# A change to a kernel

A Trainium2 kernel in raw Bass. Each change is traced through the code before it is run; then its result is given, and at the end why.

## The inputs

From the reference program:

~~~python
D_MODEL = 1024
BATCH = 1
SEQ = 512
DEPTH = 2
N_MIXERS = 2
N_RET_LAYERS = (DEPTH + 1) // 2
N_DIFF_LAYERS = DEPTH // 2
RMS_EPS = 1e-6
RET_HEADS = 4
RET_DK = D_MODEL // RET_HEADS
RET_DV = 2 * RET_DK
RET_CHUNK = 128
ROPE_BASE = 10000.0
RET_IN = 2 * RET_HEADS * RET_DK + 2 * RET_HEADS * RET_DV
DIFF_HEADS = 8
DIFF_DH = D_MODEL // (2 * DIFF_HEADS)
DIFF_DV = 2 * DIFF_DH
DIFF_IN = 4 * DIFF_HEADS * DIFF_DH + DIFF_HEADS * DIFF_DV
Q_BLOCK = 128
NEG_BIG = -1e30
REL_BUCKETS = 32
REL_MAX_EXACT = REL_BUCKETS // 2
REL_MAX_DIST = 128
D_FF = -(-8 * D_MODEL // (3 * 256)) * 256
kernel_name = "hybrid_retention_diffattn_sandwich"
_drawn_inputs = setup_inputs
def setup_inputs(seed: int = 0) -> dict:
    key = jax.random.key(seed)
    ks = jax.random.split(key, 12)
    f32 = jnp.float32
    nrm = jax.random.normal
    return {
        "x": nrm(ks[0], (BATCH, SEQ, D_MODEL), f32),
        "norm_gains": 1.0 + 0.05 * nrm(ks[1], (DEPTH, 4, D_MODEL), f32),
        "ret_w_in": nrm(ks[2], (N_RET_LAYERS, D_MODEL, RET_IN), f32) * D_MODEL ** -0.5,
        "ret_w_out": nrm(ks[3], (N_RET_LAYERS, RET_HEADS * RET_DV, D_MODEL), f32)
                     * (RET_HEADS * RET_DV) ** -0.5,
        "diff_w_in": nrm(ks[4], (N_DIFF_LAYERS, D_MODEL, DIFF_IN), f32) * D_MODEL ** -0.5,
        "diff_w_out": nrm(ks[5], (N_DIFF_LAYERS, DIFF_HEADS * DIFF_DV, D_MODEL), f32)
                      * (DIFF_HEADS * DIFF_DV) ** -0.5,
        "diff_lambda": 0.1 * nrm(ks[6], (N_DIFF_LAYERS, 4, DIFF_DH), f32),
        "diff_subln": 1.0 + 0.05 * nrm(ks[7], (N_DIFF_LAYERS, DIFF_DV), f32),
        "rel_bias_table": 0.5 * nrm(ks[8], (REL_BUCKETS, DIFF_HEADS), f32),
        "ffn_w_gate": nrm(ks[9], (DEPTH, D_MODEL, D_FF), f32) * D_MODEL ** -0.5,
        "ffn_w_up": nrm(ks[10], (DEPTH, D_MODEL, D_FF), f32) * D_MODEL ** -0.5,
        "ffn_w_down": nrm(ks[11], (DEPTH, D_FF, D_MODEL), f32) * D_FF ** -0.5,
    }
def setup_inputs(seed=0):
    import zlib
    import numpy as np
    out = dict(_drawn_inputs(seed))
    spreads = {}
    factors = {}
    for name, (base, spread) in spreads.items():
        noise = np.random.default_rng([zlib.crc32(name.encode()), seed]).standard_normal(out[name].shape)
        drawn = base * np.exp(spread * noise) if base else spread * noise
        out[name] = __import__('jax').numpy.asarray(drawn.astype(out[name].dtype))
    for name, factor in factors.items():
        out[name] = (out[name] * factor).astype(out[name].dtype)
    return out
~~~

## The kernel

This version passes the check below. Parts that the changes do not touch are left out, as marked.

~~~python
from contextlib import ExitStack
import concourse.bass as bass
import numpy as np
from concourse import mybir
F32 = mybir.dt.float32
F32R = mybir.dt.float32r
BF16 = mybir.dt.bfloat16
ACT = mybir.ActivationFunctionType
ALU = mybir.AluOpType
AX_X = mybir.AxisListType.X
P = 128
S = 512
D = 1024
ST = S // P
KT = D // P
EPS = 1e-6
BANK = 512
RET_HEADS = 4
RET_DK = D // RET_HEADS
RET_DV = 2 * RET_DK
DIFF_HEADS = 8
DIFF_DH = D // (2 * DIFF_HEADS)
DIFF_DV = 2 * DIFF_DH
GROUP = 2
GROUPS = DIFF_HEADS // GROUP
# ... lines 26 to 30 left out
UNIT = 2048
HALF = UNIT // 2
PACKED = S + 384 + P + 256
RET_OFF = {3: 0, 2: 512, 0: 896, 1: 1024}
OFF = {1: 0, 3: 256, 2: 768, 0: 1152}
RET_N = 6
RETO_U = RET_N * RET_HEADS
RETO_N = RET_HEADS * RET_DV // (2 * P)
FFN_N = FT // 2
GU_U = [RETO_U + RETO_N, 0]
DN_U = [GU_U[0] + 2 * FFN_N, 0]
DIFF_U = DN_U[0] + FFN_N
DIFF_N = 4
DIFFO_U = DIFF_U + DIFF_N * GROUPS
DIFFO_N = KT // 2
GU_U[1] = DIFFO_U + DIFFO_N
DN_U[1] = GU_U[1] + 2 * FFN_N
CLOSERS = [(RETO_U, RETO_N), (DN_U[0], FFN_N), (DIFFO_U, DIFFO_N), (DN_U[1], FFN_N)]
CLOSER_BASE = [sum(n for _, n in CLOSERS[:c]) for c in range(4)]
PRIME = 2
def build(nc, A, out):
    bias_rows = nc.dram_tensor("bias_rows", (DIFF_HEADS, 640), F32, kind="Internal").ap()
    bias_tiles = nc.dram_tensor("bias_tiles", (DIFF_HEADS, P, S), F32, kind="Internal").ap()
    with ExitStack() as ctx:
# ... lines 55 to 62 left out
        w_hi = [sb(f"w_hi{i}", [P, UNIT], F32R) for i in range(2)]
# ... lines 64 to 74 left out
        rel = sb("rel", [BUCKETS + 1, DIFF_HEADS])
        stat = [sb(f"stat{j}", [P, 33]) for j in range(GROUP)]
# ... lines 77 to 89 left out
        with ExitStack() as ffn:
            hidden = sb("hidden", [P, FT, S], within=ffn)
            sil = sb("sil", [P, 2, S], within=ffn)
            spare_hi = sb("spare_hi", [P, UNIT], F32R, ffn)
            spare_lo = sb("spare_lo", [P, UNIT], F32R, ffn)
            act_hi = [sb(f"act_hi{i}", [P, 2, S], F32R, ffn) for i in range(3)]
            act_lo = [sb(f"act_lo{i}", [P, 2, S], F32R, ffn) for i in range(3)]
        with ExitStack() as diff:
            oT = sb("oT", [P, KT, S], within=diff)
            q_hi = sb("q_hi", [P, GROUP, S], F32R, diff)
            q_lo = sb("q_lo", [P, GROUP, S], F32R, diff)
            k_hi = sb("k_hi", [P, GROUP, S], F32R, diff)
            k_lo = sb("k_lo", [P, GROUP, S], F32R, diff)
            v_parts = sb("v_parts", [P, ST, GROUP, 2, DIFF_DV], F32R, diff)
            o_n = [sb(f"o_n{j}", [P, ST, P], within=diff) for j in range(GROUP)]
            nbias = [sb(f"nbias{j}", [P, S], within=diff) for j in range(GROUP)]
            sb("under_spare", [P, 2 * UNIT], within=diff)
# ... lines 107 to 112 stand in the diff
            return ps[:, b * BANK:(b + n) * BANK]
        def scores(t, i):
# ... lines 115 to 122 stand in the diff
        w_split = sem("w_split")
        w_used = sem("w_used")
        w_pool = sem("w_pool")
        a_hi_made = sem("a_hi_made")
        a_split = sem("a_split")
# ... lines 128 to 135 left out
        nbias_in = [sem(f"nbias_in{j}") for j in range(GROUP)]
# ... lines 137 to 185 left out
        v_hi_made = sem("v_hi_made")
        v_split = sem("v_split")
        qk_mm = sem("qk_mm")
        shared_bank = sem("shared_bank")
        inputs_seen = sem("inputs_seen")
        lg_made = sem("lg_made")
# ... lines 192 to 205 left out
        o_normed = sem("o_normed")
        o_turned = sem("o_turned")
        oT_made = sem("oT_made")
# ... lines 209 to 212 left out
        gate_w = [A["ffn_w_gate"][l].rearrange("(k p) n -> p k n", p=P) for l in range(2)]
        up_w = [A["ffn_w_up"][l].rearrange("(k p) n -> p k n", p=P) for l in range(2)]
        close_w = [w.rearrange("(k p) n -> p k n", p=P) for w in (
            A["ret_w_out"][0], A["ffn_w_down"][0], A["diff_w_out"][0], A["ffn_w_down"][1])]
# ... lines 217 to 226 stand in the diff
            return bass.AP(tensor=src.tensor, offset=src.offset, ap=[[0, P], [1, n]])
        def weight_parts(slot):
            return (w_hi[slot][:], w_lo[slot][:]) if slot < 2 else (spare_hi[:], spare_lo[:])
        def last_slots(c):
            a, b = (CLOSERS[c][0] + CLOSERS[c][1] - 1) % 2, (CLOSERS[c][0] + CLOSERS[c][1]) % 2
            return (b, 2, a, b) if c == 1 else (2, b, a, 2)
        def closing_steps(c, step, eng):
            n = CLOSERS[c][1]
# ... lines 235 to 244 left out
        def _(sp):
            def load(u, slot, src, free=True):
                if free:
                    sp.wait_ge(w_split, u - 1 + PRIME)
                k, n = src.shape[1], src.shape[2]
                dst = raw[slot][:, 0:k * n].rearrange("p (k n) -> p k n", k=k)
                sp.dma_start(dst, src).then_inc(raw_in[slot], 16)
            def decay_of(h):
                sp.dma_start(decay[:], A["decay"][:, bass.ds(h * PACKED, PACKED)]).then_inc(decay_in, 16)
            def ret_columns(first, h, n, j=None):
                tiles = slice(0, KT) if j is None else slice(4 * j, 4 * j + 4)
                return ret_in_w[:, tiles, bass.ds(h * n + first, n)]
# ... lines 257 to 272 left out
            sp.wait_ge(w_split, PRIME)
# ... lines 274 to 279 left out
            def closing(c):
                u0, n = CLOSERS[c]
                def step(i, par):
                    load(u0 + i, (u0 + par) % 2, close_w[c][:, bass.ds(2 * i, 2), :])
                load(u0, u0 % 2, close_w[c][:, 0:2, :])
                gain = A["norm_gains"][c // 2]
                sp.wait_ge(pre_scaled, ST * (c + 1))
                if c:
                    sp.wait_ge(post_scaled, ST * c)
                else:
                    sp.wait_ge(qk_split, 2 * RET_HEADS)
                sp.dma_start(g_post[:], spread(gain[2 * (c % 2) + 1], D)).then_inc(gpost_in, 16)
                if c < 3:
                    nxt = A["norm_gains"][(c + 1) // 2][2 * ((c + 1) % 2)]
                    sp.dma_start(g_pre[:], spread(nxt, D)).then_inc(gpre_in, 16)
                def but_first(i, par):
                    if not (isinstance(i, int) and i == 0):
                        step(i, par)
                closing_steps(c, but_first, sp)
                for i in range(n - 3, n):
                    step(i, i)
# ... lines 301 to 305 left out
            s0, s1 = DIFF_U % 2, (DIFF_U + 1) % 2
# ... lines 307 to 312 left out
            def bias_tile(head, j):
                src = bias_tiles[bass.ds(head, 1)].rearrange("a p s -> (a p) s")
                sp.dma_start(nbias[j][:], src).then_inc(nbias_in[j], 16)
# ... lines 316 to 323 left out
            with sp.Fori(0, GROUPS - 1) as g:
# ... lines 325 to 327 left out
                for j in range(GROUP):
                    sp.wait_ge(lg_made, 16 * g + 8 * j + 8)
# ... lines 330 to 339 left out
        def _(pool):
# ... lines 341 to 343 left out
            def rsqrt(mean_sq, ms_sem, ms_n, out_ap, done, cols):
                nc.gpsimd.tensor_tensor(out_ap, mean_sq, eps[:, 0:cols], ALU.add).then_inc(ms_sem, 1)
                pool.wait_ge(ms_sem, ms_n)
                nc.gpsimd.tensor_tensor(out_ap, out_ap, expo[:, 0:cols], ALU.pow).then_inc(done, 1)
# ... lines 348 to 353 left out
            def boundary(c):
                post(c, 0)
                post(c, 1)
                if c == 3:
                    post(c, 2)
                    post(c, 3)
                    return
                pre(c + 1, 0)
                pre(c + 1, 1)
                post(c, 2)
                u = CLOSERS[c][0] + CLOSERS[c][1] + 1
                high, low = weight_parts(last_slots(c)[3])
                pool.wait_ge(w_hi_made, u + 1)
                nc.gpsimd.tensor_tensor(low[:, 0:HALF], raw[u % 2][:, 0:HALF], high[:, 0:HALF].bitcast(F32),
                                        ALU.subtract).then_inc(w_pool, 1)
                pre(c + 1, 2)
                post(c, 3)
                pre(c + 1, 3)
# ... lines 372 to 395 left out
        def _(act):
# ... lines 397 to 401 left out
            def prep(u, slot, high=None, used=None, size=UNIT):
                act.wait_ge(w_used, (u - 1 if used is None else used) + PRIME)
                act.wait_ge(raw_in[slot], 8 * (u - slot) + 16)
                high = w_hi[slot][:] if high is None else high
                nc.scalar.activation(high, raw[slot][:, 0:size], ACT.Copy).then_inc(w_hi_made, 1)
            def mean_square(src, col, done, before):
# ... lines 408 to 412 left out
                nc.scalar.activation(junk[:, 0:n], src, ACT.Square, scale=n ** -0.5, accum_out=ssq[:, col:col + 1]).then_inc(done, 1)
# ... lines 414 to 422 left out
            def pre_high(c, t):
                act.wait_ge(pre_turned, ST * c + t + 1)
                nc.scalar.activation(h_hi[:, :, t * P:(t + 1) * P],
                                     turned_rows(c, t), ACT.Copy).then_inc(h_hi_made, 1)
            def post_square(c, t):
                if t < ST - 1:
                    act.wait_ge(row_done, (ST - 1) * c + t + 1)
                else:
                    act.wait_ge(w_used, CLOSERS[c][0] + CLOSERS[c][1] + PRIME)
# ... lines 432 to 434 left out
                mean_square(bank(2 * t, 2), t, post_ssq, before)
            def boundary(c):
                nxt = CLOSERS[c][0] + CLOSERS[c][1]
                if c == 3:
                    for t in range(ST):
                        post_square(c, t)
                    return
                slots = last_slots(c)
                post_square(c, 0)
                post_square(c, 1)
                pre_square(c + 1, 0)
                pre_square(c + 1, 1)
                prep(nxt, nxt % 2, weight_parts(slots[2])[0], used=nxt - 2)
                pre_high(c + 1, 0)
                post_square(c, 2)
                pre_high(c + 1, 1)
                prep(nxt + 1, (nxt + 1) % 2, weight_parts(slots[3])[0], used=nxt - 1)
                pre_square(c + 1, 2)
                post_square(c, 3)
                pre_square(c + 1, 3)
                pre_high(c + 1, 2)
# ... lines 456 to 462 stand in the diff
                    prep(u0 + i + 1, (u0 + par + 1) % 2)
                    a_high(c, i + 1, (u0 + par + 1) % 2)
                closing_steps(c, step, act)
                slots = last_slots(c)
                a_high(c, n - 2, 2)
                prep(u0 + n - 2, (u0 + n) % 2, weight_parts(slots[0])[0], used=u0 + n - 4 if slots[0] == 2 else None)
                prep(u0 + n - 1, (u0 + n - 1) % 2, weight_parts(slots[1])[0], used=u0 + n - 3)
                a_high(c, n - 1, (u0 + n) % 2)
                boundary(c)
            def gate_up(l):
                def step(i, first=False, last=False):
                    u = GU_U[l] + 2 * i
                    if first:
                        prep(u + 2, u % 2, used=u)
                    else:
                        prep(u + 1, (GU_U[l] + 1) % 2)
                    act.wait_ge(w_used, u + 1 + PRIME)
                    act.wait_ge(hid_made, 1 + FFN_N * l + i)
                    nc.scalar.activation(sil[:], bank(0, 2).rearrange("p (a s) -> p a s", a=2), ACT.Silu)\
                        .then_inc(sil_made, 1)
                    if not first:
                        prep(u + 2, GU_U[l] % 2)
                    if last:
                        a_high(2 * l + 1, 0, (u + 2) % 2)
                step(0, first=True)
                with act.Fori(1, FFN_N - 1) as i:
                    step(i)
                step(FFN_N - 1, last=True)
# ... lines 491 to 493 left out
            prep(0, 0)
# ... lines 495 to 503 left out
            act.dma_start(bias_rows, tmp[0:DIFF_HEADS, 1, 0:640]).then_inc(bias_stored, 16)
# ... lines 505 to 507 left out
            def ret_head(h, last=False):
                u = 1 + RET_N * h
                for j in range(2):
                    prep(u + 1 + j, j)
                    act.wait_ge(rot_made, 2 * h + 1 + j)
                    nc.scalar.activation(qk_hi[:, 2 * j:2 * j + 2, :], tmp[:, 0, :].rearrange("p (a s) -> p a s", a=2),
                                         ACT.Copy).then_inc(qk_hi_made, 1)
                prep(u + 3, 0)
                for t in range(ST):
                    if t < ST - 1:
                        act.wait_ge(rv_row, (ST - 1) * h + t + 1)
                    else:
                        act.wait_ge(w_used, u + 3 + PRIME)
                    nc.scalar.activation(rv_hi[:, t, :], bank(4 + t), ACT.Copy).then_inc(rv_hi_made, 1)
                prep(u + 4, 1)
                act.wait_ge(inner_made, h + 1)
                nc.scalar.activation(in_hi[:], tmp[:].rearrange("p a d -> p (a d)")[:, 0:PACKED],
                                     ACT.Copy).then_inc(inner_hi_made, 1)
                prep(u + 5, 0)
                for t in range(ST):
                    act.wait_ge(ret_mm, ST * h + t + 1)
                    mean_square(bank(t), 8 + t, ret_ssq, [(ret_ssq, ST * h + t)] if t else [])
                if last:
                    a_high(0, 0, RETO_U % 2)
                for t in range(ST):
                    if t < ST - 1:
                        act.wait_ge(gate_row, (ST - 1) * h + t + 1)
                    else:
                        act.wait_ge(w_used, u + 5 + PRIME)
                    nc.scalar.activation(gated[:, t, :], bank(4 + t), ACT.Silu).then_inc(gate_made, 1)
                if not last:
                    prep(u + 6, 1)
                for t in range(ST):
                    act.wait_ge(y_turned, ST * h + t + 1)
                    nc.scalar.activation(yT[:, bass.ds(4 * h, 4), t * P:(t + 1) * P],
                                         bank(t).rearrange("p (a s) -> p a s", a=4), ACT.Copy).then_inc(yT_made, 1)
            with act.Fori(0, RET_HEADS - 1) as h:
                ret_head(h)
            ret_head(RET_HEADS - 1, last=True)
            closing(0)
            gate_up(0)
            closing(1)
            def q_high(j, b):
# ... lines 551 to 558 stand in the diff
                    e = lg[j][:, i, OFF[t]:OFF[t] + (t + 1) * P]
                    nc.scalar.activation(e, e, ACT.Exp, bias=stat[j][:, 4 * i + t:4 * i + t + 1], scale=-1.0,
                                         accum_out=stat[j][:, 8 + 4 * i + t:9 + 4 * i + t]).then_inc(exp_made, 1)
            def aT_high(head):
                act.wait_ge(a_turned, head + 1)
                nc.scalar.activation(aT_hi[:], turned_maps, ACT.Copy).then_inc(aT_hi_made, 1)
# ... lines 565 to 567 left out
            def oT_copy(head, j, b):
                act.wait_ge(o_turned, head + 1)
                nc.scalar.activation(oT[:, bass.ds(head, 1), :].rearrange("p a s -> p (a s)"), bank(b), ACT.Copy,
                                     scale=subg[:, 1:2]).then_inc(oT_made, 1)
            s0, s1 = DIFF_U % 2, (DIFF_U + 1) % 2
            def prep_v(u, used):
                prep(u, s0, spare_hi[:, 0:HALF], used, HALF)
                prep(u + 1, s1, spare_hi[:, HALF:UNIT], used, HALF)
            act.wait_ge(w_used, DIFF_U + 1 + PRIME)
            for j in range(GROUP):
                q_high(j, j)
            prep_v(DIFF_U + 2, DIFF_U + 1)
            act.wait_ge(w_used, DIFF_U + 2 + PRIME)
            for j in range(GROUP):
                k_high(j, 2 + j)
            with act.Fori(0, GROUPS - 1) as g:
                u = DIFF_U + 2 + DIFF_N * g
                head = 2 * g
                prep(u + 2, s0, used=u)
                exps(head, 0)
                prep(u + 3, s1, used=u)
                act.wait_ge(v_half, g + 1)
                v_high(0)
                act.wait_ge(w_used, u + 2 + PRIME)
                v_high(1)
                exps(head + 1, 1)
# ... lines 594 to 596 left out
                act.wait_ge(w_used, u + 3 + PRIME)
# ... lines 598 to 600 left out
                prep_v(u + 4, u + 2)
                act.wait_ge(k_tile, g + 1)
                k_high(0, k_bank[0])
                o_square(head + 1, 1)
# ... lines 605 to 627 stand in the diff
        def _(dve):
            nc.vector.memset(rel[BUCKETS:BUCKETS + 1, :], MASKED).then_inc(set_up, 1)
            dve.sem_inc(w_split, PRIME)
            dve.sem_inc(w_used, PRIME)
            dve.sem_inc(hid_made, 1)
            dve.sem_inc(yT_made, ST)
            dve.sem_inc(oT_made, 1)
            def low(out_ap, whole, high, done):
                nc.vector.tensor_tensor(out_ap, whole, high.bitcast(F32), ALU.subtract).then_inc(done, 1)
            def prep(u, slot, place=None):
                high, rest = weight_parts(slot if place is None else place)
                dve.wait_ge(w_hi_made, u + 1)
                low(rest, raw[slot][:], high, w_split)
# ... lines 641 to 652 left out
            def pre_low(c, t):
                dve.wait_ge(h_hi_made, ST * c + t + 1)
                low(h_lo[:, :, t * P:(t + 1) * P], turned_rows(c, t),
                    h_hi[:, :, t * P:(t + 1) * P], h_split)
            def post_scale(c, t):
# ... lines 658 to 664 left out
                nc.vector.scalar_tensor_tensor(out=tmp[:, POST_PLACE[t], :], in0=bank(2 * t, 2),
# ... lines 666 to 671 left out
            def boundary(c):
                for t in range(2 if c < 3 else ST):
                    post_scale(c, t)
                    post_add(c, t)
                if c == 3:
                    return
                nxt = CLOSERS[c][0] + CLOSERS[c][1]
                slots = last_slots(c)
                pre_scale(c + 1, 0)
                pre_scale(c + 1, 1)
                prep(nxt, nxt % 2, slots[2])
                pre_low(c + 1, 0)
                post_scale(c, 2)
                pre_low(c + 1, 1)
                post_add(c, 2)
                dve.wait_ge(w_hi_made, nxt + 2)
                dve.wait_ge(w_pool, c + 1)
                high, rest = weight_parts(slots[3])
                low(rest[:, HALF:UNIT], raw[(nxt + 1) % 2][:, HALF:UNIT], high[:, HALF:UNIT], w_split)
                post_scale(c, 3)
                post_add(c, 3)
                pre_scale(c + 1, 2)
                pre_scale(c + 1, 3)
                pre_low(c + 1, 2)
                pre_low(c + 1, 3)
# ... lines 697 to 703 stand in the diff
                    prep(u0 + i + 1, (u0 + par + 1) % 2)
                    a_low(c, i + 1, (u0 + par + 1) % 2)
                closing_steps(c, step, dve)
                slots = last_slots(c)
                a_low(c, n - 2, 2)
                prep(u0 + n - 2, (u0 + n) % 2, slots[0])
                prep(u0 + n - 1, (u0 + n - 1) % 2, slots[1])
                a_low(c, n - 1, (u0 + n) % 2)
                boundary(c)
            def gate_up(l):
                def step(i, first=False, last=False):
                    u = GU_U[l] + 2 * i
                    if not first:
                        prep(u + 1, (GU_U[l] + 1) % 2)
                    prep(u + 2, GU_U[l] % 2)
                    if last:
                        a_low(2 * l + 1, 0, (u + 2) % 2)
                    dve.wait_ge(sil_made, FFN_N * l + i + 1)
                    dve.wait_ge(w_used, u + 2 + PRIME)
                    nc.vector.tensor_tensor(hidden[:, bass.ds(2 * i, 2), :], sil[:],
                                            bank(2, 2).rearrange("p (a s) -> p a s", a=2), ALU.mult)\
                        .then_inc(hid_made, 1)
                step(0, first=True)
                with dve.Fori(1, FFN_N - 1) as i:
                    step(i)
                step(FFN_N - 1, last=True)
# ... lines 730 to 732 left out
            prep(0, 0)
# ... lines 734 to 738 left out
            nc.vector.tensor_copy(tmp[0:DIFF_HEADS, 1, 0:640], ps[0:DIFF_HEADS, 6 * BANK:6 * BANK + 640]).then_inc(bias_cp, 1)
# ... lines 740 to 755 left out
            def ret_head(h, last=False):
# ... lines 757 to 759 left out
                for j in range(2):
                    prep(u + 1 + j, j)
                    dve.wait_ge(w_used, u + 1 + j + PRIME)
# ... lines 763 to 775 left out
                for t in range(ST):
                    dve.wait_ge(rv_hi_made, ST * h + t + 1)
                    low(rv_lo[:, t, :], bank(4 + t), rv_hi[:, t, :], rv_split)
                prep(u + 4, 1)
# ... lines 780 to 784 left out
                low(in_lo[:], inner, in_hi[:], inner_split)
                prep(u + 5, 0)
                if last:
                    a_low(0, 0, RETO_U % 2)
                dve.wait_ge(ret_rstd, h + 1)
                for t in range(ST):
                    dve.wait_ge(gate_made, ST * h + t + 1)
                    nc.vector.scalar_tensor_tensor(out=gated[:, t, :], in0=bank(t), scalar=rstd[:, 8 + t:9 + t],
                                                   in1=gated[:, t, :], op0=ALU.mult, op1=ALU.mult).then_inc(y_made, 1)
                if not last:
                    prep(u + 6, 1)
            with dve.Fori(0, RET_HEADS - 1) as h:
                ret_head(h)
            ret_head(RET_HEADS - 1, last=True)
            closing(0)
            gate_up(0)
            closing(1)
            def q_low(head, j, b):
                dve.wait_ge(q_hi_made, head + 1)
                nc.vector.scalar_tensor_tensor(out=q_lo[:, j, :], in0=bank(b), scalar=-(DIFF_DH ** -0.5),
                                               in1=q_hi[:, j, :].bitcast(F32), op0=ALU.mult,
                                               op1=ALU.subtract).then_inc(q_split, 1)
# ... lines 807 to 816 stand in the diff
                nc.vector.memset(stat[j][:, 32:33], 0.0).then_inc(inputs_seen, 1)
                dve.wait_ge(lam_made, 3)
                for n, (t, i) in enumerate(ORDER):
                    w = (t + 1) * P
                    nc.vector.tensor_tensor_reduce(out=lg[j][:, i, OFF[t]:OFF[t] + w], in0=scores(t, i),
                                                   in1=nbias[j][:, S - w:S], scale=1.0, scalar=3e38,
                                                   op0=ALU.add, op1=ALU.min,
                                                   accum_out=stat[j][:, 4 * i + t:4 * i + t + 1]).then_inc(lg_made, 1)
            def over_sums(head, j):
                st = stat[j]
                dve.wait_ge(inputs_seen, head + 1)
                dve.wait_ge(exp_made, 8 * head + 8)
                nc.vector.reciprocal(st[:, 16:24], st[:, 8:16]).then_inc(recip_made, 1)
                dve.wait_ge(recip_made, head + 1)
                nc.vector.tensor_scalar(st[:, 20:24], st[:, 20:24], lam[:, 5:6], None, ALU.mult).then_inc(lam_scaled, 1)
# ... lines 832 to 838 left out
            def aT_low(head):
                dve.wait_ge(aT_hi_made, head + 1)
                low(aT_lo[:], turned_maps, aT_hi[:], aT_split)
            def o_sum(head, j):
                dve.wait_ge(o_mm, head + 1)
                parts = bank(o_bank[j], 2).rearrange("p (t a d) -> p t d a", t=ST, a=2)
                nc.vector.tensor_reduce(o_n[j][:], parts, AX_X, ALU.add).then_inc(o_summed, 1)
            def o_norm(head, j):
# ... lines 847 to 850 left out
                nc.vector.tensor_tensor(o_n[j][:], o_n[j][:],
                                        st[:, 28:32].unsqueeze(2).to_broadcast([P, ST, P]), ALU.mult)\
                    .then_inc(o_normed, 1)
            s0, s1 = DIFF_U % 2, (DIFF_U + 1) % 2
# ... lines 855 to 861 left out
            for j in range(GROUP):
                k_low(j, j, 2 + j)
            with dve.Fori(0, GROUPS - 1) as g:
# ... lines 865 to 867 left out
                prep(u + 2, s0)
                over_sums(head, 0)
                prep(u + 3, s1)
                v_low(g, 0)
                attn(head, 0)
                v_low(g, 1)
                logits(head + 1, 1)
                q_low(head + 2, 0, q_bank[0])
                over_sums(head + 1, 1)
# ... lines 877 to 887 left out
            g, head = GROUPS - 1, DIFF_HEADS - GROUP
            logits(head, 0)
            prep(DIFFO_U, s0)
            over_sums(head, 0)
# ... lines 892 to 908 stand in the diff
        def _(pe):
            def three(out_ap, a_hi, a_lo, b_hi, b_lo, start, stop):
                nc.tensor.matmul(out_ap, a_hi, b_hi, start=start, stop=False)
                nc.tensor.matmul(out_ap, a_hi, b_lo, start=False, stop=False)
                return nc.tensor.matmul(out_ap, a_lo, b_hi, start=False, stop=stop)
            def column_tile(w, m, out_bank, cols=slice(0, S)):
                wh, wl = (x.rearrange("p (k n) -> p k n", k=KT)[:, :, m * P:(m + 1) * P] for x in w)
                for k in range(KT):
                    mm = three(bank(out_bank)[:, cols], wh[:, k, :], wl[:, k, :], h_hi[:, k, cols], h_lo[:, k, cols],
                               k == 0, k == KT - 1)
                return mm
            def columns(u, slot, banks):
                pe.wait_ge(w_split, u + 1 + PRIME)
                for m in range(2):
                    mm = column_tile(weight_parts(slot), m, banks[m])
                mm.then_inc(w_used, 1)
            def row_tile(w, t, tiles, out_ap, n, first):
                wh, wl = (x.rearrange("p (k n) -> p k n", k=tiles) for x in w)
                at = slice(t * P, (t + 1) * P)
                for k in range(tiles):
                    kk = first + k
                    mm = three(out_ap, h_hi[:, kk, at], h_lo[:, kk, at], wh[:, k, :], wl[:, k, :], kk == 0, kk == KT - 1)
                return mm
            def ret_rows(u, slot, half, before=None, row_sem=None):
                pe.wait_ge(w_split, u + 1 + PRIME)
                for t in range(ST):
                    if before:
                        before(t)
                    mm = row_tile(weight_parts(slot), t, 4, bank(4 + t), RET_DV, 4 * half)
                    if row_sem is not None and t < ST - 1:
                        mm.then_inc(row_sem, 1)
                mm.then_inc(w_used, 1)
            def turn_rows(c, t):
                pe.wait_ge(pre_scaled, ST * c + t + 1)
                if c == 0 and t >= 2:
                    pe.wait_ge(h_split, t - 1)
                rows = turned_rows(c, t)
# ... lines 946 to 985 stand in the diff
                        mm.then_inc(row_done, 1)
            def after_closing(c):
                u = CLOSERS[c][0] + CLOSERS[c][1]
                for half in range(2):
                    cols = slice(half * 256, half * 256 + 256)
                    pe.wait_ge(h_split, ST * (c + 1) + 2 * half + 2)
                    for j in range(2):
                        pe.wait_ge(w_split, u + j + 1 + PRIME)
                        for m in range(2):
                            mm = column_tile(weight_parts(last_slots(c)[2 + j]), m, 2 * j + m, cols)
                            if half == 0 and (j, m) == (1, 0):
                                turn_rows(c + 1, 2)
                                turn_rows(c + 1, 3)
                        if half:
                            mm.then_inc(w_used, 1)
# ... lines 1001 to 1014 left out
            for at, n in ((0, BANK), (BANK, 640 - BANK)):
                mm = nc.tensor.matmul(ps[0:DIFF_HEADS, 6 * BANK + at:6 * BANK + at + n], rel[:],
# ... lines 1017 to 1022 left out
            pe.wait_ge(w_split, 1 + PRIME)
# ... lines 1024 to 1028 left out
            mm.then_inc(w_used, 1)
# ... lines 1030 to 1035 left out
            def ret_head(h, last=False):
# ... lines 1037 to 1042 left out
                for m in (0, 1, 3, 2):
                    n = (ST - m) * P
                    at = RET_OFF[ST - 1 - m]
# ... lines 1046 to 1052 left out
                for t in range(ST):
                    for m in range(t + 1):
                        at = RET_OFF[ST - 1 - m] + (t - m) * P
# ... lines 1056 to 1076 left out
            def between_ffn(l):
                def between(m):
# ... lines 1079 to 1084 left out
            def attention_scores(head, j):
                pe.wait_ge(q_split, head + 1)
                pe.wait_ge(k_split, head + 1)
                for n, pair in enumerate(PAIRS):
                    if n == len(PAIRS) - 1:
                        pe.wait_ge(shared_bank, head + 1)
                    for part in range(3):
                        for t, i in pair:
                            d = slice(DIFF_DH * i, DIFF_DH * (i + 1))
                            q = (q_hi, q_hi, q_lo)[part][d, j, t * P:(t + 1) * P]
                            k = (k_hi, k_lo, k_hi)[part][d, j, 0:(t + 1) * P]
# ... lines 1096 to 1098 left out
                mm.then_inc(qk_mm, 1)
            def turn_maps(head, j):
                for t in range(ST):
                    pe.wait_ge(attn_made, ST * head + t + 1)
                    for k in range(t + 1):
                        at = slice(OFF[t] + k * P, OFF[t] + (k + 1) * P)
                        mm = nc.tensor.transpose(turned_maps[:, at], lg[j][:, 0, at], ident[:])
                mm.then_inc(a_turned, 1)
            def attention_out(head, j):
                pe.wait_ge(aT_split, head + 1)
                for t in range(ST):
                    o = bank(o_bank[j], 2)[:, t * 2 * P:(t + 1) * 2 * P]
                    for k in range(t + 1):
                        at = slice(OFF[t] + k * P, OFF[t] + (k + 1) * P)
                        v = v_parts[:, k, j].rearrange("p a d -> p (a d)")
                        nc.tensor.matmul(o, aT_hi[:, at], v, start=k == 0, stop=False)
                        mm = nc.tensor.matmul(o, aT_lo[:, at], v, start=False, stop=k == t)
                mm.then_inc(o_mm, 1)
            def turn_o(head, j, b):
                pe.wait_ge(o_normed, head + 1)
# ... lines 1119 to 1127 stand in the diff
            pe.wait_ge(k_split, GROUP)
            with pe.Fori(0, GROUPS - 1) as g:
                u = DIFF_U + 2 + DIFF_N * g
                head = 2 * g
                attention_scores(head, 0)
                pe.wait_ge(oT_made, head + 1)
                pe.wait_ge(w_split, u + 2 + PRIME)
                v_tiles(0).then_inc(v_half, 1)
                v_tiles(1).then_inc(w_used, 2)
                pe.wait_ge(lg_made, 8 * head + 8)
                attention_scores(head + 1, 1)
                pe.wait_ge(w_split, u + 3 + PRIME)
                column_tile(weight_parts(s0), 0, q_bank[0]).then_inc(q_tile, 1)
                pe.wait_ge(v_split, 2 * g + 2)
                pe.wait_ge(lg_made, 8 * head + 16)
                turn_maps(head, 0)
                column_tile(weight_parts(s0), 1, q_bank[1]).then_inc(w_used, 1)
                attention_out(head, 0)
                turn_maps(head + 1, 1)
                pe.wait_ge(w_split, u + 4 + PRIME)
                pe.wait_ge(q_split, head + 4)
                column_tile(weight_parts(s1), 0, k_bank[0]).then_inc(k_tile, 1)
                attention_out(head + 1, 1)
# ... lines 1151 to 1157 stand in the diff
            pe.wait_ge(w_split, u + 2 + PRIME)
# ... lines 1159 to 1181 stand in the diff
POST_PLACE = (0, 1, 1, 0)
def pre_place(c, t):
    return 2 if c == 0 else (2, 0, 2, 1)[t]
PAIRS = [[(1, 0), (0, 1)], [(3, 0), (3, 1)], [(2, 0), (2, 1)], [(0, 0), (1, 1)]]
ORDER = sum(PAIRS, [])
def constants():
    f32 = np.float32
    half = RET_DK // 2
    inv = f32(10000.0) ** (-np.arange(half, dtype=f32) / f32(half))
# ... lines 1191 to 1195 left out
    for m in range(ST):
        n = (ST - m) * P
        d = np.arange(n)[None, :] - key
        at = RET_OFF[ST - 1 - m]
        decay[:, :, at:at + n] = np.where(d >= 0, np.exp(np.maximum(d, 0) * log_gamma[:, None, None]), 0.0)
# ... lines 1201 to 1225 left out
~~~

## The check

Each version is built for the chip and then run in the instruction-level simulator with its race detector on. The run must end, and the outputs must be finite and agree with the reference within bounds. A version can fail by a data race, a semaphore race, a deadlock, NaN or inf, wrong values, a read of memory that it has not written, or a refusal by the build. The simulator fills memory that was never written with NaN and refuses most reads of bytes that still belong to an earlier tile.

## Change 1, to the kernel above

~~~diff
--- before.py
+++ after.py
@@ -107,6 +107,7 @@
             aT_hi = sb("aT_hi", [P, PACKED], F32R, diff)
             aT_lo = sb("aT_lo", [P, PACKED], F32R, diff)
             lg0 = sb("lg0", [P, 2, PACKED], within=diff)
+        act_parts = [*zip(act_hi, act_lo), (q_hi, q_lo), (k_hi, k_lo)]
         lg = [lg0[:], tmp[:].rearrange("p a d -> p (a d)")[:, 0:2 * PACKED].rearrange("p (i n) -> p i n", i=2)]
         ps = ctx.enter_context(nc.psum_tensor("ps", [P, 8 * BANK], F32))
         def bank(b, n=1):
@@ -115,8 +116,9 @@
             at = 4 * BANK + 256 * i if t == 1 else 2 * BANK * i + OFF[t] - 256
             return ps[:, at:at + (t + 1) * P]
         turned_maps = ps[:, 4 * BANK + 256:7 * BANK]
+        oT_bank = (5, 6)
+        last_oT_bank = (4, 6)
         o_bank = (1, 5)
-        oT_bank = ((5, 6), (6, 7))
         q_bank, k_bank, v_bank = (7, 0), (0, 7), (5, 6)
         raw_in = [sem(f"raw_in{i}") for i in range(2)]
         w_hi_made = sem("w_hi_made")
@@ -217,10 +219,11 @@
         def turned_rows(c, t):
             b = 2 * (t % 2) if c == 0 else 2 * t
             return bank(b, 2).rearrange("p (k s) -> p k s", k=KT)
-        def v_rows(t):
-            return bank(v_bank[t // 2])[:, 256 * (t % 2):256 * (t % 2) + 256]
-        def two_rows(half):
-            return bank(v_bank[half]).rearrange("p (t j n) -> p t j n", t=2, j=GROUP)
+        def v_rows(t, last=False):
+            b = 7 if last and t >= 2 else v_bank[t // 2]
+            return bank(b)[:, 256 * (t % 2):256 * (t % 2) + 256]
+        def two_rows(half, last=False):
+            return bank(7 if last and half else v_bank[half]).rearrange("p (t j n) -> p t j n", t=2, j=GROUP)
         def o_part(j, part):
             return bank(o_bank[j], 2).rearrange("p (t a d) -> p t a d", t=ST, a=2)[:, :, part, :]
         def spread(src, n):
@@ -456,7 +459,7 @@
                 pre_high(c + 1, 3)
             def a_high(c, i, slot):
                 src = (yT, hidden, oT, hidden)[c]
-                nc.scalar.activation(act_hi[slot][:], src[:, bass.ds(2 * i, 2), :], ACT.Copy).then_inc(a_hi_made, 1)
+                nc.scalar.activation(act_parts[slot][0][:], src[:, bass.ds(2 * i, 2), :], ACT.Copy).then_inc(a_hi_made, 1)
             def closing(c):
                 u0, n = CLOSERS[c]
                 def step(i, par):
@@ -551,8 +554,8 @@
                 nc.scalar.activation(q_hi[:, j, :], bank(b), ACT.Copy, scale=-(DIFF_DH ** -0.5)).then_inc(q_hi_made, 1)
             def k_high(j, b):
                 nc.scalar.activation(k_hi[:, j, :], bank(b), ACT.Copy).then_inc(k_hi_made, 1)
-            def v_high(half):
-                nc.scalar.activation(v_parts[:, 2 * half:2 * half + 2, :, 0, :], two_rows(half), ACT.Copy).then_inc(v_hi_made, 1)
+            def v_high(half, last=False):
+                nc.scalar.activation(v_parts[:, 2 * half:2 * half + 2, :, 0, :], two_rows(half, last), ACT.Copy).then_inc(v_hi_made, 1)
             def exps(head, j):
                 for n, (t, i) in enumerate(ORDER):
                     act.wait_ge(lg_made, 8 * head + n + 1)
@@ -605,23 +608,30 @@
                 act.wait_ge(w_used, u + 4 + PRIME)
                 k_high(1, k_bank[1])
                 for j in range(GROUP):
-                    oT_copy(head + j, j, oT_bank[0][j])
+                    oT_copy(head + j, j, oT_bank[j])
             g, head, u = GROUPS - 1, DIFF_HEADS - GROUP, DIFFO_U - 2
             prep(DIFFO_U, s0, used=u)
             exps(head, 0)
             act.wait_ge(v_half, g + 1)
             v_high(0)
+            prep(DIFFO_U + 1, s1, used=u)
+            act.wait_ge(qk_mm, head + 2)
+            a_high(2, 0, 3)
+            exps(head + 1, 1)
             act.wait_ge(w_used, u + 2 + PRIME)
-            v_high(1)
-            exps(head + 1, 1)
+            v_high(1, last=True)
             aT_high(head)
+            a_high(2, 1, 4)
+            prep(DIFFO_U + 2, s0, spare_hi[:], used=DIFFO_U)
             o_square(head, 0)
             aT_high(head + 1)
+            oT_copy(head, 0, last_oT_bank[0])
             o_square(head + 1, 1)
-            a_high(2, 0, DIFFO_U % 2)
-            for j in range(GROUP):
-                oT_copy(head + j, j, oT_bank[1][j])
-            closing(2)
+            a_high(2, 2, 2)
+            oT_copy(head + 1, 1, last_oT_bank[1])
+            prep(DIFFO_U + 3, s1, w_hi[s0][:], used=DIFFO_U + 1)
+            a_high(2, 3, 0)
+            boundary(2)
             gate_up(1)
             closing(3)
         @block.vector
@@ -697,7 +707,8 @@
             def a_low(c, i, slot):
                 src = (yT, hidden, oT, hidden)[c]
                 dve.wait_ge(a_hi_made, CLOSER_BASE[c] + i + 1)
-                low(act_lo[slot][:], src[:, bass.ds(2 * i, 2), :], act_hi[slot][:], a_split)
+                high, rest = act_parts[slot]
+                low(rest[:], src[:, bass.ds(2 * i, 2), :], high[:], a_split)
             def closing(c):
                 u0, n = CLOSERS[c]
                 def step(i, par):
@@ -807,10 +818,10 @@
             def k_low(head, j, b):
                 dve.wait_ge(k_hi_made, head + 1)
                 low(k_lo[:, j, :], bank(b), k_hi[:, j, :], k_split)
-            def v_low(g, half):
+            def v_low(g, half, last=False):
                 dve.wait_ge(v_hi_made, 2 * g + half + 1)
                 at = slice(2 * half, 2 * half + 2)
-                low(v_parts[:, at, :, 1, :], two_rows(half), v_parts[:, at, :, 0, :], v_split)
+                low(v_parts[:, at, :, 1, :], two_rows(half, last), v_parts[:, at, :, 0, :], v_split)
             def logits(head, j):
                 dve.wait_ge(qk_mm, head + 1)
                 dve.wait_ge(nbias_in[j], 8 * (head - j) + 16)
@@ -892,17 +903,23 @@
             v_low(g, 0)
             attn(head, 0)
             logits(head + 1, 1)
-            v_low(g, 1)
+            a_low(2, 0, 3)
+            prep(DIFFO_U + 1, s1)
+            over_sums(head + 1, 1)
+            v_low(g, 1, last=True)
             aT_low(head)
-            over_sums(head + 1, 1)
             attn(head + 1, 1)
+            a_low(2, 1, 4)
             o_sum(head, 0)
             aT_low(head + 1)
             o_norm(head, 0)
+            prep(DIFFO_U + 2, s0, 2)
             o_sum(head + 1, 1)
-            a_low(2, 0, DIFFO_U % 2)
             o_norm(head + 1, 1)
-            closing(2)
+            a_low(2, 2, 2)
+            prep(DIFFO_U + 3, s1, s0)
+            a_low(2, 3, 0)
+            boundary(2)
             gate_up(1)
             closing(3)
         @block.tensor
@@ -946,40 +963,44 @@
                 for k in range(KT):
                     mm = nc.tensor.transpose(rows[:, k, :], tmp[:, pre_place(c, t), k * P:(k + 1) * P], ident[:])
                 mm.then_inc(pre_turned, 1)
-            def closing(c, order, between=None):
-                u0, n = CLOSERS[c]
-                def row(i, slot, act_slot, t, start=False, stop=False):
-                    wh, wl = (w.rearrange("p (k n) -> p k n", k=2) for w in weight_parts(slot))
-                    at = slice(t * P, (t + 1) * P)
-                    for k in range(2):
-                        for half in range(2):
-                            cols = slice(half * BANK, (half + 1) * BANK)
-                            mm = three(bank(2 * t + half), act_hi[act_slot][:, k, at], act_lo[act_slot][:, k, at],
-                                       wh[:, k, cols], wl[:, k, cols], start and k == 0, stop and k == 1)
-                    return mm
-                def ready(i):
-                    pe.wait_ge(w_split, u0 + i + 1 + PRIME)
-                    pe.wait_ge(a_split, CLOSER_BASE[c] + i + 1)
+            def bank_part(weights, acts, b, k, start, stop):
+                at, cols = slice(b // 2 * P, (b // 2 + 1) * P), slice(b % 2 * BANK, (b % 2 + 1) * BANK)
+                wh, wl = (w.rearrange("p (k n) -> p k n", k=2) for w in weights)
+                return three(bank(b), acts[0][:, k, at], acts[1][:, k, at], wh[:, k, cols], wl[:, k, cols], start, stop)
+            def row(slot, act_slot, t, start=False, stop=False):
+                for k in range(2):
+                    for half in range(2):
+                        mm = bank_part(weight_parts(slot), act_parts[act_slot], 2 * t + half, k,
+                                       start and k == 0, stop and k == 1)
+                return mm
+            def ready(c, i):
+                pe.wait_ge(w_split, CLOSERS[c][0] + i + 1 + PRIME)
+                pe.wait_ge(a_split, CLOSER_BASE[c] + i + 1)
+            def closing(c, order, between):
+                u0 = CLOSERS[c][0]
                 def step(i, par):
-                    ready(i)
+                    ready(c, i)
                     first = isinstance(i, int) and i == 0
                     slot = (u0 + par) % 2
                     for m, t in enumerate(order if first else range(ST)):
-                        if first and between:
+                        if first:
                             between(m)
-                        mm = row(i, slot, slot, t, first)
+                        mm = row(slot, slot, t, first)
                     mm.then_inc(w_used, 1)
                 closing_steps(c, step, pe)
+                last_rows(c, LAST_ROWS)
+            def last_rows(c, rows):
+                u0, n = CLOSERS[c]
                 slots = last_slots(c)
-                places = ((slots[2], slots[2]), (slots[0], 2), (slots[1], (u0 + n) % 2))
-                for m, t in LAST_ROWS:
+                places = ((slots[2], slots[2]), (slots[0], 2), (slots[1], (u0 + n) % 2 if c != 2 else 0))
+                for m, t in rows:
                     if t == 0:
-                        ready(n - 3 + m)
+                        ready(c, n - 3 + m)
                     if c < 3 and (m, t) == (2, 2):
                         turn_rows(c + 1, 0)
                     if c < 3 and (m, t) == (1, 3):
                         turn_rows(c + 1, 1)
-                    mm = row(n - 3 + m, *places[m], t, stop=m == 2)
+                    mm = row(*places[m], t, stop=m == 2)
                     if t == ST - 1:
                         mm.then_inc(w_used, 1)
                     elif m == 2:
@@ -1119,9 +1140,9 @@
                 for t in range(ST):
                     mm = nc.tensor.transpose(bank(b)[:, t * P:(t + 1) * P], o_n[j][:, t, :], ident[:])
                 mm.then_inc(o_turned, 1)
-            def v_tiles(half):
+            def v_tiles(half, last=False):
                 for t in (2 * half, 2 * half + 1):
-                    mm = row_tile(weight_parts(2), t, KT, v_rows(t), 256, 0)
+                    mm = row_tile(weight_parts(2), t, KT, v_rows(t, last), 256, 0)
                 return mm
             s0, s1 = DIFF_U % 2, (DIFF_U + 1) % 2
             after_closing(1)
@@ -1151,7 +1172,7 @@
                 column_tile(weight_parts(s1), 1, k_bank[1]).then_inc(w_used, 1)
                 pe.wait_ge(o_normed, head + 2)
                 for j in range(GROUP):
-                    turn_o(head + j, j, oT_bank[0][j])
+                    turn_o(head + j, j, oT_bank[j])
             g, head, u = GROUPS - 1, DIFF_HEADS - GROUP, DIFFO_U - 2
             attention_scores(head, 0)
             pe.wait_ge(oT_made, head + 1)
@@ -1159,23 +1180,34 @@
             v_tiles(0).then_inc(v_half, 1)
             pe.wait_ge(lg_made, 8 * head + 8)
             attention_scores(head + 1, 1)
-            v_tiles(1).then_inc(w_used, 2)
+            v_tiles(1, last=True).then_inc(w_used, 2)
+            def ahead(i, banks):
+                ready(2, i)
+                for b in banks:
+                    for k in range(2):
+                        mm = bank_part(weight_parts((s0, s1)[i]), act_parts[3 + i], b, k, (i, k) == (0, 0), False)
+                return mm
+            pe.wait_ge(lg_made, 8 * head + 16)
+            pe.wait_ge(v_split, 2 * g + 1)
+            turn_maps(head, 0)
+            ahead(0, (0, 3))
             pe.wait_ge(v_split, 2 * g + 2)
-            pe.wait_ge(lg_made, 8 * head + 16)
-            turn_maps(head, 0)
+            ahead(0, (7,))
             attention_out(head, 0)
             turn_maps(head + 1, 1)
+            ahead(1, (0, 3, 7))
             attention_out(head + 1, 1)
-            def between_diff(m):
-                if m == 1:
-                    pe.wait_ge(o_normed, head + 2)
-                if m == 2:
-                    for j in range(GROUP):
-                        turn_o(head + j, j, oT_bank[1][j])
-                if m == 3:
-                    pe.wait_ge(oT_made, DIFF_HEADS + 1)
-            pe.wait_ge(o_normed, head + 1)
-            closing(2, (0, 2, 1, 3), between_diff)
+            turn_o(head, 0, last_oT_bank[0])
+            for i in range(2):
+                ahead(i, (1, 2))
+            turn_o(head + 1, 1, last_oT_bank[1])
+            pe.wait_ge(oT_made, head + 2)
+            ahead(0, (4, 5))
+            pe.wait_ge(oT_made, head + 3)
+            ahead(0, (6,)).then_inc(w_used, 1)
+            last_rows(2, [(1, 0), (1, 1), (2, 0), (2, 1)])
+            ahead(1, (4, 5, 6)).then_inc(w_used, 1)
+            last_rows(2, [(1, 2), (2, 2), (1, 3), (2, 3)])
             gate_up(1)
             closing(3, (2, 3, 0, 1), between_ffn(1))
 LAST_ROWS = [(0, 0), (0, 1), (1, 0), (1, 1), (2, 0), (2, 1), (0, 2), (1, 2), (0, 3), (2, 2), (1, 3), (2, 3)]
~~~

### Trace

1. Hunks, in order.
- `act_parts` has five pairs; index 3 is `(q_hi, q_lo)`, 4 is `(k_hi, k_lo)`.
- The last oT banks become 4 and 6. The last half-1 V moves from bank 6 to bank 7.
- ACT tail: new order, `a_high` into slots 3, 4, 2, 0, preps of DIFFO_U+1..3 inline, then `boundary(2)`.
- DVE tail mirrors it. `over_sums(head + 1)` now precedes `v_low(g, 1)`.
- PE: `bank_part`, `row`, `ready` and `last_rows` are factored out. `closing` loses the default of `between`. The tail runs units 0 and 1 bank by bank through `ahead`.

2. Constants. RETO_U=24, RETO_N=8, GU_U[0]=32, FFN_N=11, DN_U[0]=54, DIFF_U=65, DIFFO_U=81, DIFFO_N=4, GU_U[1]=85. CLOSER_BASE=0,8,19,23. s0=1, s1=0, g=3, head=6, u=79. `last_slots(2)`: a=0, b=1, giving (2,1,0,2).

3. Do weight places agree? Unit 81 is in w[1], 82 in w[0], 83 in spare, 84 in w[1] on both ACT and DVE (`w_hi[s0]`; `prep(DIFFO_U + 3, s1, s0)`). PE reads `(s0, s1)[i]` for 81 and 82. `places` gives (2,2) for 83 and (1,0) for 84. The act slots are 3, 4, 2, 0 on all three engines.

4. Are weights overwritten too early?
- Prep 82 waits w_used 81: unit 78 in w[0] is done.
- Prep 83 waits 83, which `v_tiles(1, last=True).then_inc(w_used, 2)` supplies; both V units have left spare.
- Prep 84 waits 84, given by `ahead(0, (6,)).then_inc`, the last use of unit 81.
- Boundary prep 85 into w[0] waits 85, given by `ahead(1, (4, 5, 6))`.
- (1,3) gives 86 and (2,3) gives 87, equal to 81+4+2. The count closes.

5. Raw loads: SP asks w_split u+1. Unit 82 needs 80 split, 83 needs 81, 84 needs 82. DVE splits 81, 82, 83, 84 in that order, each one loadable before its prep. The SP tail lines 330 to 339 are left out and unchanged.

6. Can q_hi be overwritten while still read? `act.wait_ge(qk_mm, head + 2)` waits for 8, incremented by the final matmul of `attention_scores(7)`; matmuls complete in program order. That code waited q_split and k_split of 8, so the DVE low parts are finished as well. `a_low` follows a_hi_made 20, and k_hi/k_lo follow later on the same proof. Shapes are [P,2,S] F32R on both sides.

7. Aliasing, in bytes. ffn: hidden 0–45056, sil to 49152, spares to 65536, act_hi 65536–77824, act_lo 77824–90112. diff: oT 0–16384, q/k to 32768, v_parts to 40960, o_n to 45056, nbias to 49152, under_spare to 65536, aT_hi to 70656, aT_lo to 75776, lg0 to 86016.
- The spares are shielded, so prep 83 during attention hits nothing.
- act_hi[2] (73728–77824) covers aT_lo and lg0. It is written after `o_square(head + 1, 1)`, whose input comes from `o_sum`, which waited o_mm 8. The wait inside `o_square` is left out; the earlier version put act_hi[1] over aT_hi and aT_lo behind the same call. `turn_maps(6)` read lg0 before that.
- act_lo[2] starts at 86016, clear of lg0.
- act_hi[0] is over aT_hi and act_lo[0] over lg0; both follow w_used 84, behind every attention matmul.

8. Does `a_high` read oT before ACT's own copies land? Heads 4,5: PE waits oT_made 7 before v_half 4, which ACT awaits. Heads 6,7: PE waits oT_made 9 before giving w_used 84, and ACT's prep 84 waits for that before `a_high(2, 3, 0)`. Queue order alone is not relied on.

9. PSUM through the tail. Scores use banks 0–4, turned maps half of 4 plus 5 and 6, o banks 1,2 and 5,6.
- V half 1 into bank 7: its previous content was the K tile of head 7, read before k_split 8, which `attention_scores(7)` awaited.
- `turn_maps(6)` needs bank 5: v_split 7. It needs bank 4: lg_made 64. Bank 6: oT_made 7.
- `ahead(0, (0, 3))`: lg_made 64 covers the scores. `ahead(0, (7,))`: v_split 8.
- `attention_out(6)` takes banks 1,2, while V's second half is split by then.
- `turn_maps(7)` follows aT_split 7. `attention_out(7)` on banks 5,6 follows aT_split 8.
- `turn_o(6)` into bank 4: aT_split 8 covers the last reader of the maps.
- `ahead(i, (1, 2))`: o_normed 7 comes after `o_sum(6)`, `o_square(6)` and `o_norm(6)` have used them.
- `turn_o(7)` into bank 6: o_normed 8 comes after `o_sum(7)`, `o_square(7)` and `o_norm(7)` have used 5 and 6.
- Banks 4,5 wait oT_made 8, bank 6 waits 9.

Engines therefore stay on different banks, as the Trainium skill's PSUM page asks.

10. Accumulation. `(i, k) == (0, 0)` starts each of the eight banks once, and no other group enters a bank between its start and its stop. Each bank gets units 81 and 82 before `last_rows` stops it: banks 0–3 before (1,0), 4–7 before (1,2). The skill states that a first_mm clears a whole bank; no start hits an open sum.

11. Is there a cycle?
- PE at `ahead(0)` needs a_split 20 and w_split 84: DVE does `a_low(2, 0, 3)` after logits(7), which needs qk_mm 8, already issued.
- `ahead(1)` needs a_split 21: ACT's `a_high(2, 1, 4)` follows `aT_high(6)`, needing only `turn_maps(6)`; DVE's attn(7) needs exps(7), also ahead.
- ACT's `oT_copy(6)` precedes `o_square(7)`. `turn_o(6)` needs o_normed 7, whose `o_norm(6)` follows `aT_low(7)`; `aT_high(7)` is before that copy. It closes.
- `turn_o(7)` needs o_normed 8, from `o_square(7)` and Pool; ACT is past the copy. DVE's prep 83 needs w_hi_made 84, made earlier.
- ACT's prep 84 needs oT_made 9, which ACT has produced. (2,0) then finds w_split 87 and a_split 23.
- `turn_rows(3, 0)` needs pre_scaled 13, reachable from row_done 7 and 8.

12. `closing(c, order, between)` has no default, and the calls for c=0 and c=1 are left out, so a missing argument cannot be checked. For other closers `row`, `ready` and `last_rows(c, LAST_ROWS)` repeat the old arithmetic.

13. Weighing. No printed line gives a fault. The riskiest new access is `a_high(2, 3, 0)`, reading fresh oT and writing over aT_hi; w_used 84 behind oT_made 9 closes both. The next is bank 7 for V, closed by k_split 8. The residue is the unseen `o_square` wait and the unseen `closing` calls. The forecast is a pass.

Verdict before the run: it passes the check (chance of passing: 85 in 100).

### Result

The version passed the check.

## Why change 1 passed

A near version failed with a data race:

~~~text
RaceCondition: Single-core race (core 0)
READ(w_lo0) without proper synchronization with prior op WRITE(w_lo0) which is DVE instruction #484, but this READ is only synchronized with DVE instructions through #483.
Prior Instruction I-2174 : DVE TensorTensor wait:S[w_hi_made]>=83 out=[dt.float32r@w_lo0_set:[[2048, 128], [1, 2048]]] in=[dt.float32@raw0_set:[[2048, 128], [1, 2048]], dt.float32@w_hi0_set:[[2048, 128], [1, 2048]]] op=AluOpType.subtract  update:S[w_split]++1
[cut]
~~~

From that version to this one:

~~~diff
--- before.py
+++ after.py
@@ -1186,5 +1186,5 @@
                 for b in banks:
                     for k in range(2):
-                        mm = bank_part(weight_parts(i), act_parts[3 + i], b, k, (i, k) == (0, 0), False)
+                        mm = bank_part(weight_parts((s0, s1)[i]), act_parts[3 + i], b, k, (i, k) == (0, 0), False)
                 return mm
             pe.wait_ge(lg_made, 8 * head + 16)
~~~

The easiest place to break is which buffer the PE reads for units 81 and 82. DIFFO_U is 81, so s0 = 1 and s1 = 0: DVE's `prep(DIFFO_U, s0)` fills `w_lo[1]` and `prep(DIFFO_U + 1, s1)` fills `w_lo[0]`. The unit's ordinal i is therefore the opposite of its slot. `bank_part(weight_parts((s0, s1)[i]), act_parts[3 + i], b, k, (i, k) == (0, 0), False)` maps ordinal to slot.

The near version had `weight_parts(i)`. Its `ahead(0, (0, 3))` calls `ready(2, 0)`, which waits for w_split 81 + 1 + 2 = 84, the split of unit 81, and then reads `w_lo[0]`. The message's writer, DVE #484, waits `w_hi_made` >= 83, which is the prep of unit 82, writes `w_lo0`, and raises w_split to 85. The read was ordered only through #483. The reader is likely a matmul of the first `ahead(0, ...)`, since the message does not name it.

The rule comes from the code and the message: a wait on unit u's split covers the slot that holds unit u, not a slot that a later unit's split fills. With unit 81 read from slot 1 and unit 82 from slot 0, the waits for 84 and 85 each cover the buffer read. Had the race not been reported, the near version would also have multiplied by the wrong unit's weights (not run).

The trace in hindsight. The forecast was right. Step 3 decided it: it put unit 81 in w[1] and unit 82 in w[0], and matched `(s0, s1)[i]` on the PE to both preps. Steps 4 and 11 add the counts: w_split 84 for unit 81, and w_used 84 before `w_hi[s0]` is refilled. Step 13 ranked `a_high(2, 3, 0)` and bank 7 as riskiest, while the near version broke at the slot choice that step 3 had closed. Step 7 leaned on the unseen wait in `o_square`, step 5 on the unseen SP tail and step 12 on unseen `closing` calls. The pass settles these for the simulator: the calls build and no race or hang arises. It says nothing about the chip.

To carry over. When a loop is unrolled into calls indexed by a unit's ordinal, check that the ordinal is turned into the buffer the producer filled, by working out the place that the producer's `prep` of that unit writes and comparing the semaphore count waited for with the write that fills that buffer.
